# Semaphore lifetime in the bias-table setup stage: five stage-local semaphores allocated by hand, then cleared and returned to the pool

A Trainium2 kernel in raw Bass, reviewed for correctness before it was run.

## The reference

~~~python
import math
import jax
import jax.numpy as jnp
from jax import lax
import numpy as np
D_MODEL = 1024
BATCH = 1
SEQ = 512
DEPTH = 1
DEC_BATCH = 8
DEC_SEQ = 4
PAST_LEN = 256
PAGE_SIZE = 128
HEAD_DIM = 64
N_HEADS_FOX = 8
N_HEADS_DIL = 8
W_FOX = N_HEADS_FOX * HEAD_DIM
W_DIL = N_HEADS_DIL * HEAD_DIM
D_MIX = W_FOX + W_DIL
N_IN = 3 * W_FOX + 3 * W_DIL + N_HEADS_FOX
DIL_CONFIGS = ((128, 1), (512, 4), (2048, 16))
MAX_WINDOW = 2048
Q_BLOCK = 128
N_BUCKETS = 32
MAX_DISTANCE = 2048
N_KEYS = 128
N_EXPERTS = N_KEYS * N_KEYS
PEER_HEADS = 8
PEER_TOPK = 16
D_QUERY = 256
PEER_BLOCK = 256
RMS_EPS = 1e-6
FORGET_BIAS_INIT = 3.0
kernel_name = "hymba_fox_dilated_peer_step"
def rmsnorm(x, g):
    x32 = x.astype(jnp.float32)
    y = x32 * lax.rsqrt(jnp.mean(x32 * x32, axis=-1, keepdims=True) + RMS_EPS)
    return (y * g.astype(jnp.float32)).astype(x.dtype)
def t5_bucket(dist):
    exact = N_BUCKETS // 2
    d32 = jnp.maximum(dist, 1).astype(jnp.float32)
    large = exact + (jnp.log(d32 / exact) / math.log(MAX_DISTANCE / exact) * (N_BUCKETS - exact)).astype(jnp.int32)
    return jnp.where(dist < exact, dist, jnp.minimum(large, N_BUCKETS - 1))
def dilation_bias(rel_bias, window, dil):
    span = window // dil
    dist = jnp.arange(span + 1, dtype=jnp.int32) * dil
    return rel_bias[t5_bucket(dist)].astype(jnp.float32)
def split_projection(xn, w_in, b_f):
    z = xn @ w_in
    lead = z.shape[:-1]
    cuts = [W_FOX, 2 * W_FOX, 3 * W_FOX, 3 * W_FOX + W_DIL, 3 * W_FOX + 2 * W_DIL, 3 * W_FOX + 3 * W_DIL]
    qa, ka, va, qb, kb, vb, fz = jnp.split(z, cuts, axis=-1)
    fox = lambda t: t.reshape(*lead, N_HEADS_FOX, HEAD_DIM)
    dil = lambda t: t.reshape(*lead, N_HEADS_DIL, HEAD_DIM)
    logf = jax.nn.log_sigmoid(fz.astype(jnp.float32) + b_f.astype(jnp.float32))
    return fox(qa), fox(ka), fox(va), dil(qb), dil(kb), dil(vb), logf
def fox_prompt(q, k, v, logf):
    b, s, h, dh = q.shape
    nb = s // Q_BLOCK
    scale = dh ** -0.5
    k32 = k.astype(jnp.float32)
    v32 = v.astype(jnp.float32)
    cum_t = jnp.cumsum(logf, axis=1).transpose(0, 2, 1)
    q_blocks = q.reshape(b, nb, Q_BLOCK, h, dh).transpose(1, 0, 2, 3, 4)
    c_blocks = cum_t.reshape(b, h, nb, Q_BLOCK).transpose(2, 0, 1, 3)
    k_pos = jnp.arange(s)
    def block(args):
        qi, ci, bi = args
        sc = jnp.einsum("bqhd,bkhd->bhqk", qi.astype(jnp.float32), k32) * scale
        sc = sc + ci[..., :, None] - cum_t[:, :, None, :]
        q_pos = bi * Q_BLOCK + jnp.arange(Q_BLOCK)
        sc = jnp.where(k_pos[None, :] <= q_pos[:, None], sc, -jnp.inf)
        p = jax.nn.softmax(sc, axis=-1)
        return jnp.einsum("bhqk,bkhd->bqhd", p, v32)
    o = lax.map(block, (q_blocks, c_blocks, jnp.arange(nb)))
    return o.transpose(1, 0, 2, 3, 4).reshape(b, s, h, dh)
def fox_sample(q, k_new, v_new, logf_new, k_past, v_past, logf_past):
    past = k_past.shape[1]
    n_new = q.shape[1]
    scale = q.shape[-1] ** -0.5
    q32 = q.astype(jnp.float32)
    cum = jnp.cumsum(jnp.concatenate([logf_past.astype(jnp.float32), logf_new], axis=1), axis=1).transpose(0, 2, 1)
    sc = jnp.concatenate([
        jnp.einsum("bqhd,bkhd->bhqk", q32, k_past.astype(jnp.float32)),
        jnp.einsum("bqhd,bkhd->bhqk", q32, k_new.astype(jnp.float32))], axis=-1) * scale
    sc = sc + cum[:, :, past:, None] - cum[:, :, None, :]
    q_pos = past + jnp.arange(n_new)
    k_pos = jnp.arange(past + n_new)
    sc = jnp.where(k_pos[None, :] <= q_pos[:, None], sc, -jnp.inf)
    p = jax.nn.softmax(sc, axis=-1)
    return (jnp.einsum("bhqk,bkhd->bqhd", p[..., :past], v_past.astype(jnp.float32))
            + jnp.einsum("bhqk,bkhd->bqhd", p[..., past:], v_new.astype(jnp.float32)))
def dilated_prompt_branch(q, k, v, bias, window, dil):
    b, s, h, dh = q.shape
    span = window // dil
    n = s // dil
    nb = -(-n // Q_BLOCK)
    n_pad = nb * Q_BLOCK
    def residue(t):
        return t.reshape(b, n, dil, h, dh).transpose(0, 2, 1, 3, 4)
    qr = jnp.pad(residue(q), ((0, 0), (0, 0), (0, n_pad - n), (0, 0), (0, 0)))
    qr = qr.reshape(b, dil, nb, Q_BLOCK, h, dh).astype(jnp.float32)
    def key_windows(t):
        tr = jnp.pad(residue(t), ((0, 0), (0, 0), (Q_BLOCK, n_pad - n), (0, 0), (0, 0)))
        tr = tr.reshape(b, dil, nb + 1, Q_BLOCK, h, dh)
        return jnp.concatenate([tr[:, :, :-1], tr[:, :, 1:]], axis=3).astype(jnp.float32)
    kw = key_windows(k)
    vw = key_windows(v)
    sc = jnp.einsum("brcqhd,brckhd->brchqk", qr, kw) * dh ** -0.5
    i = jnp.arange(Q_BLOCK)[:, None]
    j = jnp.arange(2 * Q_BLOCK)[None, :]
    dist = Q_BLOCK + i - j
    band = (dist >= 0) & (dist <= span)
    real = (jnp.arange(nb)[:, None, None] >= 1) | (j >= Q_BLOCK)[None]
    mask = band[None] & real
    sc = sc + bias[jnp.clip(dist, 0, span)].transpose(2, 0, 1)
    sc = jnp.where(mask[:, None], sc, -jnp.inf)
    m = jnp.max(sc, axis=-1, keepdims=True)
    p = jnp.exp(sc - m)
    den = jnp.sum(p, axis=-1)
    o = jnp.einsum("brchqk,brckhd->brcqhd", p / den[..., None], vw)
    lse = (m[..., 0] + jnp.log(den)).transpose(0, 1, 2, 4, 3)
    o = o.reshape(b, dil, n_pad, h, dh)[:, :, :n].transpose(0, 2, 1, 3, 4).reshape(b, s, h, dh)
    lse = lse.reshape(b, dil, n_pad, h)[:, :, :n].transpose(0, 2, 1, 3).reshape(b, s, h)
    return o, lse
def combine_dilations(outs, lses):
    w = jax.nn.softmax(jnp.stack(lses, axis=0), axis=0)
    return jnp.sum(w[..., None] * jnp.stack(outs, axis=0), axis=0)
def dilated_prompt(q, k, v, rel_bias):
    outs, lses = [], []
    for window, dil in DIL_CONFIGS:
        o, l = dilated_prompt_branch(q, k, v, dilation_bias(rel_bias, window, dil), window, dil)
        outs.append(o)
        lses.append(l)
    return combine_dilations(outs, lses)
def dilated_sample(q, k_ext, v_ext, n_buf, rel_bias):
    n_new = q.shape[1]
    dh = q.shape[-1]
    q32 = q.astype(jnp.float32)
    outs, lses = [], []
    for window, dil in DIL_CONFIGS:
        span = window // dil
        idx = n_buf + jnp.arange(n_new)[:, None] - jnp.arange(span + 1)[None, :] * dil
        valid = idx >= 0
        idx = jnp.maximum(idx, 0)
        kg = jnp.take(k_ext, idx, axis=1).astype(jnp.float32)
        vg = jnp.take(v_ext, idx, axis=1).astype(jnp.float32)
        sc = jnp.einsum("bqhd,bqjhd->bhqj", q32, kg) * dh ** -0.5
        sc = sc + dilation_bias(rel_bias, window, dil).T[:, None, :]
        sc = jnp.where(valid, sc, -jnp.inf)
        m = jnp.max(sc, axis=-1, keepdims=True)
        p = jnp.exp(sc - m)
        den = jnp.sum(p, axis=-1)
        outs.append(jnp.einsum("bhqj,bqjhd->bqhd", p / den[..., None], vg))
        lses.append((m[..., 0] + jnp.log(den)).transpose(0, 2, 1))
    return combine_dilations(outs, lses)
def merge_heads(o_fox, o_dil, g_fox, g_dil, w_out, dtype):
    lead = o_fox.shape[:-2]
    y = jnp.concatenate([rmsnorm(o_fox.reshape(*lead, W_FOX), g_fox),
                         rmsnorm(o_dil.reshape(*lead, W_DIL), g_dil)], axis=-1)
    return (y.astype(dtype) @ w_out).astype(dtype)
def peer(xn, w_query, sub_keys, u_tab, v_tab):
    lead = xn.shape[:-1]
    x2 = xn.reshape(-1, D_MODEL)
    t = x2.shape[0]
    nblk = -(-t // PEER_BLOCK)
    xb = jnp.pad(x2, ((0, nblk * PEER_BLOCK - t), (0, 0))).reshape(nblk, PEER_BLOCK, D_MODEL)
    half = D_QUERY // 2
    k1 = sub_keys[0].astype(jnp.float32)
    k2 = sub_keys[1].astype(jnp.float32)
    def block(xt):
        q = (xt @ w_query).astype(jnp.float32).reshape(PEER_BLOCK, PEER_HEADS, D_QUERY)
        s1 = jnp.einsum("thc,nc->thn", q[..., :half], k1)
        s2 = jnp.einsum("thc,nc->thn", q[..., half:], k2)
        v1, i1 = lax.top_k(s1, PEER_TOPK)
        v2, i2 = lax.top_k(s2, PEER_TOPK)
        cand = (v1[..., :, None] + v2[..., None, :]).reshape(PEER_BLOCK, PEER_HEADS, PEER_TOPK * PEER_TOPK)
        cidx = (i1[..., :, None] * N_KEYS + i2[..., None, :]).reshape(PEER_BLOCK, PEER_HEADS, PEER_TOPK * PEER_TOPK)
        top, pos = lax.top_k(cand, PEER_TOPK)
        eidx = jnp.take_along_axis(cidx, pos, axis=-1)
        g = jax.nn.softmax(top, axis=-1)
        hid = jnp.einsum("thkd,td->thk", u_tab[eidx].astype(jnp.float32), xt.astype(jnp.float32))
        a = g * jax.nn.gelu(hid, approximate=False)
        return jnp.einsum("thk,thkd->td", a, v_tab[eidx].astype(jnp.float32))
    out = lax.map(block, xb).reshape(nblk * PEER_BLOCK, D_MODEL)[:t]
    return out.reshape(*lead, D_MODEL).astype(xn.dtype)
def setup_inputs(seed: int = 0) -> dict:
    key = jax.random.key(seed)
    ks = jax.random.split(key, 24)
    f32 = jnp.float32
    n_pages = PAST_LEN // PAGE_SIZE
    n_used = DEC_BATCH * n_pages
    n_pool = n_used + max(1, n_used // 4)
    win_buf = min(MAX_WINDOW, PAST_LEN)
    def nrm(k, shape, scale):
        return jax.random.normal(k, shape, f32) * scale
    return {
        "x_prompt": nrm(ks[0], (BATCH, SEQ, D_MODEL), 1.0),
        "x_sample": nrm(ks[1], (DEC_BATCH, DEC_SEQ, D_MODEL), 1.0),
        "cache_k_fox": nrm(ks[2], (DEPTH, n_pool, PAGE_SIZE, N_HEADS_FOX, HEAD_DIM), 1.0),
        "cache_v_fox": nrm(ks[3], (DEPTH, n_pool, PAGE_SIZE, N_HEADS_FOX, HEAD_DIM), 1.0),
        "cache_logf_fox": jax.nn.log_sigmoid(FORGET_BIAS_INIT + nrm(ks[4], (DEPTH, n_pool, PAGE_SIZE, N_HEADS_FOX), 1.0)),
        "cache_k_win": nrm(ks[5], (DEPTH, DEC_BATCH, win_buf, N_HEADS_DIL, HEAD_DIM), 1.0),
        "cache_v_win": nrm(ks[6], (DEPTH, DEC_BATCH, win_buf, N_HEADS_DIL, HEAD_DIM), 1.0),
        "page_table": jax.random.permutation(ks[7], n_pool)[:n_used].reshape(DEC_BATCH, n_pages).astype(jnp.int32),
        "g_attn": 1.0 + nrm(ks[8], (DEPTH, D_MODEL), 0.02),
        "w_in": nrm(ks[9], (DEPTH, D_MODEL, N_IN), D_MODEL ** -0.5),
        "b_fgate": FORGET_BIAS_INIT + nrm(ks[10], (DEPTH, N_HEADS_FOX), 0.1),
        "g_out_fox": 1.0 + nrm(ks[11], (DEPTH, W_FOX), 0.02),
        "g_out_dil": 1.0 + nrm(ks[12], (DEPTH, W_DIL), 0.02),
        "w_out": nrm(ks[13], (DEPTH, D_MIX, D_MODEL), D_MIX ** -0.5),
        "rel_bias": nrm(ks[14], (N_BUCKETS, N_HEADS_DIL), 0.5),
        "g_ffn": 1.0 + nrm(ks[15], (DEPTH, D_MODEL), 0.02),
        "w_query": nrm(ks[16], (DEPTH, D_MODEL, PEER_HEADS * D_QUERY), D_MODEL ** -0.5),
        "sub_keys": nrm(ks[17], (DEPTH, 2, N_KEYS, D_QUERY // 2), (D_QUERY // 2) ** -0.5),
        "u_experts": nrm(ks[18], (DEPTH, N_EXPERTS, D_MODEL), D_MODEL ** -0.5),
        "v_experts": nrm(ks[19], (DEPTH, N_EXPERTS, D_MODEL), (PEER_HEADS * PEER_TOPK) ** -0.5),
        "g_final": 1.0 + nrm(ks[20], (D_MODEL,), 0.02),
    }
def reference(x_prompt, x_sample, cache_k_fox, cache_v_fox, cache_logf_fox, cache_k_win, cache_v_win,
              page_table, g_attn, w_in, b_fgate, g_out_fox, g_out_dil, w_out, rel_bias, g_ffn,
              w_query, sub_keys, u_experts, v_experts, g_final):
    hp = x_prompt
    hs = x_sample
    n_dec = x_sample.shape[0]
    win_prompt = min(MAX_WINDOW, x_prompt.shape[1])
    n_buf = cache_k_win.shape[2]
    kfp, vfp, lfp, kfs, vfs, lfs, kwp, vwp, kws, vws = [], [], [], [], [], [], [], [], [], []
    for l in range(DEPTH):
        qa, ka, va, qb, kb, vb, lf = split_projection(rmsnorm(hp, g_attn[l]), w_in[l], b_fgate[l])
        o_fox = fox_prompt(qa, ka, va, lf)
        o_dil = dilated_prompt(qb, kb, vb, rel_bias)
        hp = hp + merge_heads(o_fox, o_dil, g_out_fox[l], g_out_dil[l], w_out[l], hp.dtype)
        hp = hp + peer(rmsnorm(hp, g_ffn[l]), w_query[l], sub_keys[l], u_experts[l], v_experts[l])
        kfp.append(ka)
        vfp.append(va)
        lfp.append(lf)
        kwp.append(kb[:, -win_prompt:])
        vwp.append(vb[:, -win_prompt:])
        qa, ka, va, qb, kb, vb, lf = split_projection(rmsnorm(hs, g_attn[l]), w_in[l], b_fgate[l])
        k_past = cache_k_fox[l][page_table].reshape(n_dec, -1, N_HEADS_FOX, HEAD_DIM)
        v_past = cache_v_fox[l][page_table].reshape(n_dec, -1, N_HEADS_FOX, HEAD_DIM)
        lf_past = cache_logf_fox[l][page_table].reshape(n_dec, -1, N_HEADS_FOX)
        o_fox = fox_sample(qa, ka, va, lf, k_past, v_past, lf_past)
        o_dil = dilated_sample(qb, jnp.concatenate([cache_k_win[l], kb], axis=1),
                               jnp.concatenate([cache_v_win[l], vb], axis=1), n_buf, rel_bias)
        hs = hs + merge_heads(o_fox, o_dil, g_out_fox[l], g_out_dil[l], w_out[l], hs.dtype)
        hs = hs + peer(rmsnorm(hs, g_ffn[l]), w_query[l], sub_keys[l], u_experts[l], v_experts[l])
        kfs.append(ka)
        vfs.append(va)
        lfs.append(lf)
        kws.append(kb)
        vws.append(vb)
    y_prompt = rmsnorm(hp, g_final)
    y_sample = rmsnorm(hs, g_final)
    return (y_prompt, y_sample,
            jnp.stack(kfp), jnp.stack(vfp), jnp.stack(lfp),
            jnp.stack(kfs), jnp.stack(vfs), jnp.stack(lfs),
            jnp.stack(kwp), jnp.stack(vwp),
            jnp.stack(kws), jnp.stack(vws))
_drawn_inputs = setup_inputs
def setup_inputs(seed=0):
    import zlib
    import numpy as np
    out = dict(_drawn_inputs(seed))
    spreads = {}
    factors = {'g_out_fox': 16.925, 'g_out_dil': 17.678, 'g_ffn': 30.288, 'g_final': 8.715}
    for name, (base, spread) in spreads.items():
        noise = np.random.default_rng([zlib.crc32(name.encode()), seed]).standard_normal(out[name].shape)
        drawn = base * np.exp(spread * noise) if base else spread * noise
        out[name] = jnp.asarray(drawn.astype(out[name].dtype))
    for name, factor in factors.items():
        out[name] = (out[name] * factor).astype(out[name].dtype)
    return out
~~~

## The kernel before

This version passed the check below.

Parts that the change does not touch are left out, as marked.

~~~python
import math
import numpy as np
import concourse.bass as bass
from concourse import mybir
from contextlib import ExitStack
F32 = mybir.dt.float32
F32R = mybir.dt.float32r
U32 = mybir.dt.uint32
ACT = mybir.ActivationFunctionType
ALU = mybir.AluOpType
AX = mybir.AxisListType
P = 128
D = 1024
KD = D // P
SEQ, DEC_B, DEC_S, PAST = 512, 8, 4, 256
PAGE = 128
NS = DEC_B * DEC_S
NT = SEQ + NS
TT = SEQ // P + 1
NTP = TT * P
HALF = NT // 2
HD, NH = 64, 8
PAIRS = NH
NBK = 32
NEG = -1.0e30
EPS = 1e-6
NK = 128
TOPK = 16
DIST = SEQ + P
SCALE8 = HD ** 0.5
TD = SEQ - P
TDT = TD // P
CH = 32
NCH = TD // CH
GT = 4
NG = NK // GT
NSLOT = NH * TOPK
SG = P // NS
SR = NSLOT // SG
ROW = SG + 1
def rows(t):
    return P if t < TT - 1 else NS
def build(nc, A, O):
    ctx = ExitStack()
    persistent = ExitStack()
    def sem(name):
        return ctx.enter_context(nc.semaphore(name))
    def sb(stack, name, shape, dt=F32, side="left"):
        return stack.enter_context(nc.sbuf_tensor(name, shape, dt, side=side))
    def ps(stack, name, shape):
        return stack.enter_context(nc.psum_tensor(name, shape, F32))
    bias_dram = nc.dram_tensor("bias_rows", (2 * NH, DIST), F32, kind="Internal").ap()
    tile_dram = nc.dram_tensor("bias_tiles", (2 * NH, P, SEQ), F32, kind="Internal").ap()
    cum_dram = nc.dram_tensor("cum_rows", (2 * NH, SEQ), F32, kind="Internal").ap()
    logf_dram = nc.dram_tensor("logf_rows", (NH, NT), F32, kind="Internal").ap()
    gate_dram = nc.dram_tensor("gate_matrix", (NCH, P, NK, CH), F32, kind="Internal").ap()
    gelu_dram = nc.dram_tensor("hidden_values", (NK, P, TD), F32, kind="Internal").ap()
    with ctx:
# ... lines 59 to 64 left out
        NORM_SEMS = ("loaded", "cleared", "squared", "meaned", "rooted", "inverted", "scaled", "turned", "gained",
# ... lines 66 to 68 left out
        def norm_stage(tag, src, parts, gamma_dram, hi, lo, first_loads=None, rows_out=None):
            W = D // parts
            with ExitStack() as st:
                gamma = sb(st, tag + "_gamma", [P, KD])
                ssq = sb(st, tag + "_ssq", [P, TT, parts])
                rstd = sb(st, tag + "_rstd", [P, TT, parts])
                rsq_tmp = sb(st, tag + "_rsq", [P, TT, parts])
                sq = sb(st, tag + "_sq", [P, D])
                xs = sb(st, tag + "_xs", [P, 2, D])
                full = sb(st, tag + "_full", [P, 2, KD, P])
                tp = [ps(st, f"{tag}_tp{i}", [P, KD, P]) for i in range(2)]
                loaded, cleared, squared, meaned, rooted, inverted, scaled, turned, gained, split_hi, split_lo, chain = (
                    norm_sems[n] for n in NORM_SEMS)
                base = dict(norm_ends)
                n_loads = 0 if first_loads is None else first_loads[0]
                block = st.enter_context(nc.Block())
                @block.sync
                def _(sp):
                    sp.dma_start(gamma[:], gamma_dram).then_inc(loaded, 16)
                    if first_loads is not None:
                        first_loads[1](sp, loaded)
                @block.gpsimd
                def _(pool):
                    if hi.shape[2] > NT:
                        nc.gpsimd.memset(hi[:, :, NT:].bitcast(F32), 0.0).then_inc(cleared, 1)
                        nc.gpsimd.memset(lo[:, :, NT:].bitcast(F32), 0.0).then_inc(cleared, 1)
                def split(act, t):
                    r = rows(t)
                    act.wait_ge(gained, base["gained"] + t + 1)
                    nc.scalar.activation(hi[:, :, t * P:t * P + r], full[:, t % 2, :, :r], ACT.Copy).then_inc(split_hi, 1)
                @block.scalar
                def _(act):
                    act.wait_ge(loaded, base["loaded"] + 16 * (1 + n_loads))
                    act.wait_ge(meaned, base["meaned"] + 1)
                    for t in range(TT):
                        r = rows(t)
                        for g in range(parts):
                            if t or g:
                                act.wait_ge(squared, base["squared"] + t * parts + g)
                            nc.scalar.activation(sq[:r, g * W:(g + 1) * W], src[:r, t, g * W:(g + 1) * W], ACT.Square,
                                                 accum_out=ssq[:r, t, g:g + 1]).then_inc(squared, 1)
                    act.wait_ge(meaned, base["meaned"] + 2)
                    nc.scalar.activation(rstd[:], ssq[:], ACT.Sqrt).then_inc(rooted, 1)
                    act.wait_ge(inverted, base["inverted"] + 1)
                    for t in range(TT):
                        r = rows(t)
                        if t >= 2:
                            act.wait_ge(turned, base["turned"] + t - 1)
                        for g in range(parts):
                            nc.scalar.activation(xs[:r, t % 2, g * W:(g + 1) * W], src[:r, t, g * W:(g + 1) * W],
                                                 ACT.Copy, scale=ssq[:r, t, g:g + 1]).then_inc(scaled, 1)
                        if t >= 1:
                            split(act, t - 1)
                    split(act, TT - 1)
                @block.tensor
                def _(pe):
                    for t in range(TT):
                        r = rows(t)
                        pe.wait_ge(scaled, base["scaled"] + parts * (t + 1))
                        if t >= 2:
                            pe.wait_ge(gained, base["gained"] + t - 1)
                        for k in range(KD):
                            last = nc.tensor.transpose(tp[t % 2][:, k, :r], xs[:r, t % 2, k * P:(k + 1) * P], ident[:r, :r])
                        last.then_inc(turned, 1)
                @block.vector
                def _(dve):
                    nc.vector.memset(ssq[:], 1.0).then_inc(meaned, 1)
                    dve.wait_ge(squared, base["squared"] + TT * parts)
                    nc.vector.tensor_scalar(ssq[:], ssq[:], 1.0 / W, EPS, ALU.mult, ALU.add).then_inc(meaned, 1)
                    dve.wait_ge(rooted, base["rooted"] + 1)
                    rsqrt_refined(dve, ssq, rstd, rsq_tmp, chain, base["chain"]).then_inc(inverted, 1)
                    if rows_out is not None:
                        dve.wait_ge(inverted, base["inverted"] + 1)
                        rows_out(dve, ssq)
                    for t in range(TT):
                        r = rows(t)
                        dve.wait_ge(turned, base["turned"] + t + 1)
                        if t >= 2:
                            dve.wait_ge(split_hi, base["split_hi"] + t - 1)
                            dve.wait_ge(split_lo, base["split_lo"] + t - 1)
                        nc.vector.tensor_tensor(full[:, t % 2, :, :r], tp[t % 2][:, :, :r],
                                                gamma[:].unsqueeze(2).broadcast_to([P, KD, r]), ALU.mult).then_inc(gained, 1)
                        dve.wait_ge(split_hi, base["split_hi"] + t + 1)
                        nc.vector.tensor_tensor(lo[:, :, t * P:t * P + r], full[:, t % 2, :, :r],
                                                hi[:, :, t * P:t * P + r].bitcast(F32), ALU.subtract).then_inc(split_lo, 1)
                for n, total in zip(NORM_SEMS, (16 * (1 + n_loads), 2 * (hi.shape[2] > NT), TT * parts, 2, 1, 1, TT * parts,
                                                TT, TT, TT, TT, 4)):
                    norm_ends[n] += total
        def rsqrt_refined(dve, x, root, tmp, chain, start=0):
            count = [start]
            def link(ins):
                count[0] += 1
                ins.then_inc(chain, 1)
                dve.wait_ge(chain, count[0])
            link(nc.vector.reciprocal(root[:], root[:]))
            link(nc.vector.tensor_tensor(tmp[:], root[:], root[:], ALU.mult))
            link(nc.vector.tensor_tensor(tmp[:], tmp[:], x[:], ALU.mult))
            link(nc.vector.tensor_scalar(tmp[:], tmp[:], -0.5, 1.5, ALU.mult, ALU.add))
            return nc.vector.tensor_tensor(x[:], root[:], tmp[:], ALU.mult)
        def mm3(out, a_hi, a_lo, b_hi, b_lo, first, last):
            nc.tensor.matmul(out, a_hi, b_hi, start=first, stop=False)
            nc.tensor.matmul(out, a_hi, b_lo, start=False, stop=False)
            return nc.tensor.matmul(out, a_lo, b_hi, start=False, stop=last)
        def token_rows_product(st, tag, xhi, xlo, w, wld, w_dram, w_tiles, evacuate):
            CW = 256
            whi = sb(st, tag + "_whi", [P, 2, KD, CW], F32R)
            wlo = sb(st, tag + "_wlo", [P, 2, KD, CW], F32R)
            acc = [ps(st, f"{tag}_acc{t}", [P, CW]) for t in range(TT)]
            hi_done, lo_done, mm_done, out_done = (sem(f"{tag}_{n}") for n in ("hi_done", "lo_done", "mm_done", "out_done"))
            def on_sync(sp):
                for chunk in range(2, w_tiles):
                    sp.wait_ge(lo_done, chunk - 1)
                    sp.dma_start(w[:, chunk % 2], w_dram[chunk]).then_inc(wld[chunk % 2], 16)
            def on_scalar(act, chunks=range(w_tiles)):
                for chunk in chunks:
                    act.wait_ge(wld[chunk % 2], 16 * (chunk // 2 + 1))
                    if chunk >= 2:
                        act.wait_ge(mm_done, (chunk - 1) * TT)
                    nc.scalar.activation(whi[:, chunk % 2], w[:, chunk % 2], ACT.Copy).then_inc(hi_done, 1)
            def split_lo(dve, chunk):
                dve.wait_ge(hi_done, chunk + 1)
                nc.vector.tensor_tensor(wlo[:, chunk % 2], w[:, chunk % 2], whi[:, chunk % 2].bitcast(F32),
                                        ALU.subtract).then_inc(lo_done, 1)
            def first_on_vector(dve):
                dve.sem_inc(out_done, TT)
                split_lo(dve, 0)
                split_lo(dve, 1)
            def on_vector(dve):
                for chunk in range(w_tiles):
                    for t in range(TT):
                        if t == 2 and 1 <= chunk < w_tiles - 1:
                            split_lo(dve, chunk + 1)
                        dve.wait_ge(mm_done, chunk * TT + t + 1)
                        evacuate(t, chunk, acc[t]).then_inc(out_done, 1)
            def on_tensor(pe):
                with pe.Fori(0, w_tiles // 2) as j:
                    for u in range(2):
                        pe.wait_ge(lo_done, 2 * j + u + 1)
                        for t in range(TT):
                            pe.wait_ge(out_done, (2 * j + u) * TT + t + 1)
                            for k in range(KD):
                                last = mm3(acc[t][:], xhi[:, k, t * P:(t + 1) * P], xlo[:, k, t * P:(t + 1) * P],
                                           whi[:, u, k], wlo[:, u, k], k == 0, k == KD - 1)
                            last.then_inc(mm_done, 1)
            return on_sync, on_scalar, first_on_vector, on_vector, on_tensor
        with ExitStack() as st:
            onehot = sb(st, "onehot", [NBK + 2, DIST])
            relw = sb(st, "relw", [NBK + 2, 2 * NH])
            brow = sb(st, "brow", [2 * NH, DIST])
            zrow = sb(st, "zrow", [NH, SEQ])
            bp = ps(st, "bp", [2 * NH, DIST])
            t_ld, t_clr, t_mm, t_ev, t_out = (sem("t_" + n) for n in ("ld", "clr", "mm", "ev", "out"))
            block = st.enter_context(nc.Block())
            @block.sync
            def _(sp):
                sp.dma_start(ident[:], A["ident"]).then_inc(t_ld, 16)
                sp.dma_start(onehot[:], A["bucket_onehot"]).then_inc(t_ld, 16)
                sp.wait_ge(t_clr, 1)
                sp.dma_start(relw[:NBK, NH:], A["rel_bias"]).then_inc(t_ld, 16)
                sp.dma_start(relw[NBK:, :], A["row_kind"]).then_inc(t_ld, 16)
                sp.dma_start(h[:, 0:TT - 1, :], A["x_prompt"].rearrange("(t p) d -> p t d", p=P)).then_inc(norm_sems["loaded"], 16)
                sp.dma_start(h[:NS, TT - 1, :], A["x_sample"]).then_inc(norm_sems["loaded"], 16)
                sp.wait_ge(t_ev, 2)
                sp.dma_start(bias_dram, brow[:]).then_inc(t_out, 16)
                sp.wait_ge(t_clr, 2)
                sp.dma_start(cum_dram[NH:], zrow[:]).then_inc(t_out, 16)
                sp.wait_ge(t_out, 32)
                diagonals = bass.AP(bias_dram.tensor, P - 1, [[DIST, 2 * NH], [-1, P], [1, SEQ]])
                sp.dma_start(tile_dram, diagonals).then_inc(tiles_done, 16)
            @block.vector
            def _(dve):
                nc.vector.memset(relw[:], 0.0).then_inc(t_clr, 1)
                nc.vector.memset(zrow[:], 0.0).then_inc(t_clr, 1)
                dve.wait_ge(t_mm, 2)
                nc.vector.tensor_scalar(brow[:, :SEQ], bp[:, :SEQ], SCALE8, None, ALU.mult).then_inc(t_ev, 1)
                nc.vector.tensor_scalar(brow[:, SEQ:], bp[:, SEQ:], SCALE8, None, ALU.mult).then_inc(t_ev, 1)
            @block.tensor
            def _(pe):
                pe.wait_ge(t_ld, 64)
                nc.tensor.matmul(bp[:, :SEQ], relw[:], onehot[:, :SEQ], start=True, stop=True).then_inc(t_mm, 1)
                nc.tensor.matmul(bp[:, SEQ:], relw[:], onehot[:, SEQ:], start=True, stop=True).then_inc(t_mm, 1)
        attn = ExitStack()
        qkT = sb(attn, "qkT", [P, 2 * PAIRS, NT])
        v = sb(attn, "v", [P, TT, D])
        proj = ExitStack()
        xhi = sb(proj, "xhi", [P, KD, NTP], F32R)
        xlo = sb(proj, "xlo", [P, KD, NTP], F32R)
        w_qk = sb(proj, "pw", [P, 2, KD, P])
        w_qk_loaded = [sem(f"p_wld{u}") for u in range(2)]
        def load_w_qk(sp, loaded):
            for u in range(2):
                sp.dma_start(w_qk[:, u], A["w_qk"][u]).then_inc(w_qk_loaded[u], 16)
        norm_stage("na", h, 1, A["g_attn"], xhi, xlo, (2, load_w_qk))
        w_early = sb(proj, "pv_w", [P, 2, KD, 256])
        w_loaded = [sem(f"pv_wld{u}") for u in range(2)]
        with ExitStack() as st:
            w = w_qk
            whi = sb(st, "pwhi", [P, 2, KD, P], F32R)
            wlo = sb(st, "pwlo", [P, 2, KD, P], F32R)
            kz = sb(st, "kz", [P, NT])
            kn = sb(st, "kn", [P, TT, P])
            zp = [ps(st, f"zp{i}", [P, 2, SEQ]) for i in range(2)]
            kp = ps(st, "kp", [P, 8, P])
            wld = w_qk_loaded
            hi_done, lo_done, mm_done, ev_done, kt_done, kn_done, k_out = (
                sem("p_" + n) for n in ("hi_done", "lo_done", "mm_done", "ev_done", "kt_done", "kn_done", "k_out"))
            kcopied = sem("p_kcopied")
            kn_free = sem("p_kn_free")
            block = st.enter_context(nc.Block())
            k_outs = ((O["kfp"], O["kfs"]), (O["kwp"], O["kws"]))
            @block.sync
            def _(sp):
                with sp.Fori(0, NH - 1) as m:
                    for u in range(2):
                        sp.wait_ge(lo_done, 2 * m + u + 3)
                        sp.dma_start(w[:, u], A["w_qk"][2 * m + 2 + u]).then_inc(wld[u], 16)
                for u in range(2):
                    sp.dma_start(w_early[:, u], A["w_v"][u]).then_inc(w_loaded[u], 16)
            @block.scalar
            def _(act):
                act.sem_inc(ev_done, 2)
                def split(m, u):
                    act.wait_ge(wld[u], 16 * m + 16)
                    act.wait_ge(mm_done, 2 * m + u + 1)
                    nc.scalar.activation(whi[:, u], w[:, u], ACT.Copy).then_inc(hi_done, 1)
                def turn(m, last):
                    split(m, 1)
                    act.wait_ge(mm_done, 2 * m + 3)
                    nc.scalar.activation(qkT[:, 2 * m, :].rearrange("p (a b) -> p a b", a=2),
                                         zp[0][:, :, :HALF], ACT.Copy).then_inc(ev_done, 1)
                    if not last:
                        split(m + 1, 0)
                    act.wait_ge(mm_done, 2 * m + 4)
                    act.wait_ge(kt_done, m + 1)
                    act.wait_ge(kcopied, m + 1)
                    nc.scalar.activation(kz[:].rearrange("p (a b) -> p a b", a=2),
                                         zp[1][:, :, :HALF], ACT.Copy).then_inc(ev_done, 1)
                split(0, 0)
                with act.Fori(0, NH - 1) as m:
                    turn(m, False)
                turn(NH - 1, True)
            @block.vector
            def _(dve):
                dve.sem_inc(lo_done, 2)
                dve.sem_inc(kn_done, 1)
                dve.sem_inc(kcopied, 1)
                def split(m, u):
                    dve.wait_ge(hi_done, 2 * m + u + 1)
                    nc.vector.tensor_tensor(wlo[:, u], w[:, u], whi[:, u].bitcast(F32), ALU.subtract).then_inc(lo_done, 1)
                def turn(m, last):
                    split(m, 1)
                    if not last:
                        split(m + 1, 0)
                    dve.wait_ge(ev_done, 2 * m + 4)
                    nc.vector.tensor_copy(qkT[:, 2 * m + 1, :], kz[:]).then_inc(kcopied, 1)
                    dve.wait_ge(kt_done, m + 2)
                    dve.wait_ge(kn_free, m + 1)
                    nc.vector.tensor_copy(kn[:, 0:TT - 1], kp[:, 0:TT - 1])
                    nc.vector.tensor_copy(kn[:NS, TT - 1], kp[:NS, TT - 1]).then_inc(kn_done, 1)
                split(0, 0)
                with dve.Fori(0, NH - 1) as m:
                    turn(m, False)
                turn(NH - 1, True)
            @block.tensor
            def _(pe):
                pe.sem_inc(mm_done, 2)
                pe.sem_inc(kt_done, 1)
                def product(m, u):
                    pe.wait_ge(lo_done, 2 * m + u + 3)
                    pe.wait_ge(ev_done, 2 * m + u + 1)
                    for k in range(KD):
                        for f in range(2):
                            last = mm3(zp[u][:, f, :HALF], whi[:, u, k], wlo[:, u, k],
                                       xhi[:, k, f * HALF:(f + 1) * HALF], xlo[:, k, f * HALF:(f + 1) * HALF],
                                       k == 0, k == KD - 1)
                    last.then_inc(mm_done, 1)
                def turn_k(m):
                    pe.wait_ge(ev_done, 2 * m + 4)
                    pe.wait_ge(kn_done, m + 1)
                    for t in range(TT):
                        r = rows(t)
                        last = nc.tensor.transpose(kp[:r, t, :], kz[:, t * P:t * P + r], ident[:])
                    last.then_inc(kt_done, 1)
                product(0, 0)
                with pe.Fori(0, NH - 1) as m:
                    product(m, 1)
                    product(m + 1, 0)
                    turn_k(m)
                product(NH - 1, 1)
                turn_k(NH - 1)
            @block.gpsimd
            def _(pool):
                pool.sem_inc(kn_free, 1)
                for kind in range(2):
                    prompt_out, sample_out = k_outs[kind]
                    with pool.Fori(0, NH // 2) as j:
                        m = kind * (NH // 2) + j
                        pool.wait_ge(kn_done, m + 2)
                        pool.dma_start(prompt_out.rearrange("(t p) (c n) -> c p t n", p=P, n=P)[j], kn[:, 0:TT - 1]).then_inc(k_out, 16)
                        pool.dma_start(sample_out.rearrange("t (c n) -> c t n", n=P)[j], kn[:NS, TT - 1]).then_inc(k_out, 16)
                        pool.wait_ge(k_out, 32 * m + 32)
                        pool.sem_inc(kn_free, 1)
                pool.wait_ge(k_out, 32 * NH)
        with ExitStack() as st:
            def keep_v(t, chunk, acc):
                return nc.vector.tensor_copy(v[:, t, bass.ds(chunk * 256, 256)], acc[:])
            on_sync, on_scalar, first_on_vector, on_vector, on_tensor = token_rows_product(st, "pv", xhi, xlo, w_early, w_loaded, A["w_v"], 4, keep_v)
            wf = sb(st, "wf", [P, KD, NH])
            bf = sb(st, "bf", [NH, 1])
            gz, ga, ge, gu, gl, gd, gw = (sb(st, "g" + n, [NH, NT]) for n in ("z", "a", "e", "u", "l", "d", "w"))
            logf = sb(st, "logf", [NH, NT])
            cum = sb(st, "cum", [NH, SEQ])
            lf = sb(st, "lf", [P, TT, NH])
            zf = ps(st, "zf", [NH, 2, SEQ])
            lp = ps(st, "lp", [P, TT, NH])
            f_ld, f_mm, f_act, f_dve, f_tr, f_out = (sem("f_" + n) for n in ("ld", "mm", "act", "dve", "tr", "out"))
            block = st.enter_context(nc.Block())
            @block.sync
            def _(sp):
                sp.dma_start(wf[:], A["w_f"]).then_inc(f_ld, 16)
                sp.dma_start(bf[:], A["b_f"]).then_inc(f_ld, 16)
                sp.wait_ge(f_dve, 10)
                sp.dma_start(logf_dram, logf[:]).then_inc(f_out, 16)
                sp.dma_start(cum_dram[:NH], cum[:]).then_inc(f_out, 16)
                on_sync(sp)
                sp.wait_ge(f_dve, 11)
                sp.dma_start(O["lfp"].rearrange("(t p) h -> p t h", p=P), lf[:, 0:TT - 1]).then_inc(f_out, 16)
                sp.dma_start(O["lfs"], lf[:NS, TT - 1]).then_inc(f_out, 16)
                sp.wait_ge(f_out, 64)
            @block.scalar
            def _(act):
                on_scalar(act, range(2))
# ... lines 401 to 457 left out
        NPG = PAST // PAGE
        GB = 4
        UC = PAST + NS
# ... lines 461 to 465 left out
        T = sb(paged, "T", [P, 4, UC])
        lg = sb(paged, "lg", [P, 2, PAST + DEC_S])
        newmask = sb(paged, "newmask", [P, DEC_S])
        names = ("pt", "consts", "clear", "lg", "dil", "scan", "T", "qd", "s_mm", "l", "e", "t_mm", "et", "pv",
                 "r", "om", "os", "oev")
        sam = {n: sem("s_" + n) for n in names}
# ... lines 472 to 476 left out
        with ExitStack() as st:
# ... lines 478 to 481 left out
            L = sb(st, "L", [P, 2, SEQ])
            negm = sb(st, "negm", [P, 2])
            E = sb(st, "E", [P, 2, SEQ])
            ET = sb(st, "ET", [P, 2, 4, P])
            den = sb(st, "den", [P, 2, 4])
            rden = sb(st, "rden", [P, 2, 4])
            S = [ps(st, f"S{i}", [P, SEQ]) for i in range(2)]
            TP = [ps(st, f"TP{i}", [P, 4, P]) for i in range(2)]
            OP = [ps(st, f"OP{i}", [P, 4, HD]) for i in range(2)]
            stg = [sem(f"a_stg{u}") for u in range(2)]
            s_mm, l_done, e_done, t_mm2, t_ev2, pv_mm, r_done, o_ev, one = (
                sem("a_" + n) for n in ("s_mm", "l_done", "e_done", "t_mm", "t_ev", "pv_mm", "r_done", "o_ev", "one"))
            block = st.enter_context(nc.Block())
            QB = TT - 1
# ... lines 496 to 645 left out
        with ExitStack() as st:
# ... lines 647 to 649 left out
            L = sb(st, "sL", [P, 2, UC])
            E = sb(st, "sE", [P, 2, UC])
            ET = sb(st, "sET", [P, 2, NPG + 1, P])
# ... lines 653 to 656 left out
            S = [ps(st, f"sS{i}", [P, UC]) for i in range(2)]
            TP = [ps(st, f"sTP{i}", [P, NPG + 1, P]) for i in range(2)]
            OP = [ps(st, f"sOP{i}", [P, 512]) for i in range(2)]
            OS = [ps(st, f"sOS{i}", [NS, 512]) for i in range(2)]
# ... lines 661 to 674 left out
            def _(dve):
# ... lines 676 to 701 left out
                for i in range(4):
                    if i + 1 < 4:
                        logits(i + 1)
                    dve.wait_ge(s["t_mm"], i + 1)
                    if i >= 2:
                        dve.wait_ge(s["pv"], i - 1)
# ... lines 708 to 718 left out
            def _(act):
                for i in range(4):
                    act.wait_ge(s["l"], i + 1)
                    if i >= 2:
                        act.wait_ge(s["t_mm"], i - 1)
                    nc.scalar.activation(E[:, i % 2], L[:, i % 2], ACT.Exp, bias=negm[:, i:i + 1], scale=-1.0,
                                         accum_out=den[:, i:i + 1]).then_inc(s["e"], 1)
# ... lines 726 to 729 left out
            def _(pe):
# ... lines 731 to 751 left out
                for i, (kind, g) in enumerate(units):
# ... lines 753 to 757 left out
                    for b in range(NPG):
                        nc.tensor.transpose(TP[i % 2][:, b], E[:, i % 2, b * P:(b + 1) * P], ident[:])
                    nc.tensor.transpose(TP[i % 2][:NS, NPG], E[:, i % 2, PAST:], ident[:]).then_inc(s["t_mm"], 1)
                    pe.wait_ge(s["et"], i + 1)
                    if i >= 2:
# ... lines 763 to 818 left out
        GG = sb(pick, "GG", [P, TT, P])
# ... lines 820 to 869 left out
        RT = 6
        QX, GX = 4, 4
        NI = NCH // 2
        GTI = (NK - RT * NH - QX - GX) // NI
# ... lines 874 to 877 left out
        TK = TT * TOPK
        with ExitStack() as st:
# ... lines 880 to 887 left out
            XF = sb(st, "XF", [P, 2, TT, TOPK])
# ... lines 889 to 900 left out
            wld = w_q_loaded
            names = ("hi", "lo", "mm", "ev", "smm", "sev", "read", "topk", "exin", "ex", "sum", "chain", "clr")
            s = {n: sem("q_" + n) for n in names}
            s["c"] = keys_loaded
# ... lines 905 to 960 left out
            def _(act):
                act.sem_inc(s["ev"], 1)
                act.sem_inc(s["sev"], 1)
                act.sem_inc(gelu_done, 2)
                act.sem_inc(ge_stored[0], 16)
                act.sem_inc(ge_stored[1], 16)
                act.wait_ge(s["clr"], 1)
                def split(n, u, j):
                    act.wait_ge(wld[u], 16 * j + 16)
                    act.wait_ge(s["mm"], n + 1)
                    nc.scalar.activation(whi[:, u], w[:, u], ACT.Copy).then_inc(s["hi"], 1)
                def turn(j, last):
                    for u in range(2):
                        n = 2 * j + u
                        act.wait_ge(s["mm"], n + 3)
                        act.wait_ge(s["smm"], n + 1)
                        nc.scalar.activation(qT[:, u].rearrange("p (a b) -> p a b", a=2), zp[:, :, :HALF],
                                             ACT.Copy).then_inc(s["ev"], 1)
                        u_split_hi(act, RT * j + 2 + u, u)
                        hidden_gelu(act, RT * j + u, u)
# ... lines 981 to 1002 left out
            def _(pe):
                pe.sem_inc(s["mm"], 2)
                pe.sem_inc(s["smm"], 2)
                pe.sem_inc(h_mm, 2)
                pe.wait_ge(s["c"], 32)
                with pe.Fori(0, NH) as j:
                    for u in range(2):
                        n = 2 * j + u
                        pe.wait_ge(s["lo"], n + 3)
                        pe.wait_ge(s["ev"], n + 1)
                        for k in range(KD):
                            for f in range(2):
                                last = mm3(zp[:, f, :HALF], whi[:, u, k], wlo[:, u, k],
                                           x2hi[:, k, f * HALF:(f + 1) * HALF], x2lo[:, k, f * HALF:(f + 1) * HALF],
                                           k == 0, k == KD - 1)
                        last.then_inc(s["mm"], 1)
                        hidden_product(pe, RT * j + u, u)
                        pe.wait_ge(s["ev"], n + 2)
                        pe.wait_ge(s["sev"], n + 1)
                        for t in range(TT):
# ... lines 1023 to 1031 left out
            def _(dve):
                nc.vector.memset(sc[:], 0.0).then_inc(s["clr"], 1)
                nc.vector.memset(eidx[:, SR:], 0)
                dve.sem_inc(s["read"], 1)
                dve.wait_ge(s["c"], 32)
                LINKS = 14
# ... lines 1038 to 1118 left out
        with ExitStack() as st:
            slotT = sb(st, "slotT", [P, 3, TD])
            chunkT = sb(st, "chunkT", [P, 2, 3, CH])
            RING, AHEAD = 4, 2
# ... lines 1123 to 1128 left out
            tp = gp[0][:].rearrange("p a n -> p (a n)")[:, :TD]
            names = ("tr", "trev", "cut", "oh", "mm", "ev", "part", "x2p", "tab", "idx", "dot", "hrow", "act")
            s = {n: sem("g_" + n) for n in names}
            stored = [sem(f"g_stored{u}") for u in range(2)]
            block = st.enter_context(nc.Block())
            GR = CH // 4
            groups = [(u, r) for u in range(2) for r in range(GR)]
            N2 = 2 * GR
            RJ = 5
# ... lines 1138 to 1148 left out
            def _(pe):
                for i, src in enumerate((I1, I2, GG)):
# ... lines 1151 to 1154 left out
                    last.then_inc(s["tr"], 1)
                pe.sem_inc(s["mm"], RING)
                with pe.Fori(0, NI) as j:
                    def group(i):
                        pe.wait_ge(s["oh"], j * N2 + i + 1)
                        pe.wait_ge(s["ev"], j * N2 + i + 1)
                        for k in range(4):
                            last = nc.tensor.matmul(gp[i % 2][:, k], oh[:, i % RING, k], og[:, i % RING, k], start=True, stop=True)
                        last.then_inc(s["mm"], 1)
                    interleave(lambda i, part: hidden_product(pe, G0 + GTI * j + i, i % 2, (part,)), group)
                for e in range(GX):
# ... lines 1166 to 1199 left out
            def _(dve):
# ... lines 1201 to 1208 left out
                dve.sem_inc(s["part"], 2)
                dve.sem_inc(s["ev"], 2)
                dve.wait_ge(s["x2p"], 2)
                def build_one_hots(j, i):
                    u, r = groups[i]
                    if r == 0:
                        dve.wait_ge(s["cut"], 2 * j + u + 1)
                    dve.wait_ge(s["mm"], j * N2 + i + 1)
                    for k in range(4):
                        col = lambda q: chunkT[:, u, q, 4 * r + k:4 * r + k + 1]
# ... lines 1219 to 1268 left out
            def _(act):
# ... lines 1270 to 1277 left out
                with act.Fori(0, NI) as j:
# ... lines 1279 to 1283 left out
                    def store(j, u):
                        act.wait_ge(s["ev"], j * N2 + (u + 1) * GR + 2)
                        act.dma_start(gate_dram[2 * j + u], gst[:, u]).then_inc(stored[u], 16)
                    def group(i):
# ... lines 1288 to 1290 left out
                        if r == 0:
                            act.wait_ge(stored[u], 16 * j + 16)
                        act.wait_ge(s["mm"], j * N2 + i + RING + 1)
                        nc.scalar.activation(gst[:, u, :, 4 * r:4 * r + 4].rearrange("p i t -> p t i"), gp[i % 2][:],
                                             ACT.Copy).then_inc(s["ev"], 1)
                    interleave(tile, group)
                    store(j, 1)
# ... lines 1298 to 1321 left out
        with ExitStack() as st:
# ... lines 1323 to 1336 left out
            BT = 16
            NB = NK // BT
            BR = 4
# ... lines 1340 to 1468 left out
        with ExitStack() as st:
# ... lines 1470 to 1475 left out
            tp = ps(st, "ftp", [P, 2, SEQ])
            s = dict(ld=norm_sems["loaded"], tr=norm_sems["turned"], sq=norm_sems["squared"], ms=norm_sems["meaned"],
                     root=norm_sems["rooted"], inv=norm_sems["inverted"], scaled=norm_sems["scaled"], y=norm_sems["gained"],
                     chain=norm_sems["chain"], sum=sem("n_sum"), out=sem("n_out"))
            e = dict(ld=norm_ends["loaded"], tr=norm_ends["turned"], sq=norm_ends["squared"], ms=norm_ends["meaned"],
                     root=norm_ends["rooted"], inv=norm_ends["inverted"], scaled=norm_ends["scaled"], y=norm_ends["gained"],
                     chain=norm_ends["chain"])
# ... lines 1483 to 1490 left out
            def _(dve):
# ... lines 1492 to 1498 left out
                rsqrt_refined(dve, ssq, root, rtmp, s["chain"], e["chain"]).then_inc(s["inv"], 1)
                dve.wait_ge(s["ld"], e["ld"] + 16)
                for t in range(TT):
                    r = rows(t)
# ... lines 1503 to 1521 left out
            def _(sp):
                sp.dma_start(gf[:], A["g_final"].broadcast_to([P, D])).then_inc(s["ld"], 16)
                sp.wait_ge(s["y"], e["y"] + TT - 1)
                sp.dma_start(O["y_prompt"].rearrange("(t p) d -> p t d", p=P), y[:, 0:TT - 1]).then_inc(s["out"], 16)
# ... lines 1526 to 1557 left out
def kernel(**inputs):
# ... lines 1559 to 1564 left out
    F = NH * HD
# ... lines 1566 to 1572 left out
    arrays = {
# ... lines 1574 to 1589 left out
        "slot_sum": np.tile(np.eye(NS, dtype=np.float32), (SG, 1)),
# ... lines 1591 to 1594 left out
        "iota": np.tile(np.arange(P, dtype=np.float32), (P, 1)),
# ... lines 1596 to 1602 left out
    A = {k[3:]: nc.dram_tensor(k, a.shape, mybir.dt.from_np(a.dtype), kind="ExternalInput").ap() for k, a in arrays.items()}
    O = {k: nc.dram_tensor("out_" + k, shape, F32, kind="ExternalOutput").ap() for k, shape in outs.items()}
# ... lines 1605 to 1614 left out
~~~

## The change

The setup stage that builds the relative-bias rows uses five semaphores that nothing needs afterwards. The change allocates them directly instead of tying them to the kernel-wide `ctx`. Once the stage's block has closed, it zeroes them and gives their numbers back so that later stages can reuse them. The work inside the block is unchanged.

~~~diff
--- before.py
+++ after.py
@@ -216,9 +216,9 @@
             relw = sb(st, "relw", [NBK + 2, 2 * NH])
             brow = sb(st, "brow", [2 * NH, DIST])
             zrow = sb(st, "zrow", [NH, SEQ])
             bp = ps(st, "bp", [2 * NH, DIST])
-            t_ld, t_clr, t_mm, t_ev, t_out = (sem("t_" + n) for n in ("ld", "clr", "mm", "ev", "out"))
+            t_ld, t_clr, t_mm, t_ev, t_out = (nc.alloc_semaphore(name="t_" + n) for n in ("ld", "clr", "mm", "ev", "out"))
             block = st.enter_context(nc.Block())
             @block.sync
             def _(sp):
                 sp.dma_start(ident[:], A["ident"]).then_inc(t_ld, 16)
@@ -246,8 +246,9 @@
             def _(pe):
                 pe.wait_ge(t_ld, 64)
                 nc.tensor.matmul(bp[:, :SEQ], relw[:], onehot[:, :SEQ], start=True, stop=True).then_inc(t_mm, 1)
                 nc.tensor.matmul(bp[:, SEQ:], relw[:], onehot[:, SEQ:], start=True, stop=True).then_inc(t_mm, 1)
+        nc.clear_and_free_semaphores([t_ld, t_clr, t_mm, t_ev, t_out])
         attn = ExitStack()
         qkT = sb(attn, "qkT", [P, 2 * PAIRS, NT])
         v = sb(attn, "v", [P, TT, D])
         proj = ExitStack()
~~~

## The check

The check is the build for the chip, then a run in the instruction-level simulator with its race detector on. The run must end, and the outputs must be finite and agree with the reference within bounds. The ways it can end:

A. it passes
B. a data race: two accesses to the same memory (SBUF, PSUM or DRAM) that nothing orders, a PSUM bank conflict among them
C. a semaphore race: a wait that different increments can meet, or an increment or clear that is not ordered with a wait and can change what the wait sees
D. deadlock or hang: instructions wait on each other for ever, whether the build finds the cycle, the simulator stops, or the run times out
E. NaN or inf turns up in an output or on the way
F. wrong values: finite, but they differ from the reference by more than the check allows
G. a read of memory that was never written or still holds another tile's data, or an access out of bounds
H. the build refuses the kernel: no space, an operand or instruction that the hardware rules do not allow, or a check of the builder such as low-precision accumulation
I. the chip stops the program with an error

## The review, before the run

Only the lifetime of `t_ld`, `t_clr`, `t_mm`, `t_ev` and `t_out` changes. No tile, bank, shape or arithmetic moves, so the questions are what precedes the clear and what may follow it.

**Before the clear: counts inside the block.**
- `t_ld`: four DMAs (`ident`, `onehot`, two into `relw`) give 64, and the tensor engine runs `pe.wait_ge(t_ld, 64)`. The two `h` loads count on `norm_sems["loaded"]`.
- `t_clr`: two memsets, and sync waits for 1 and then 2.
- `t_mm`: two matmuls, and vector waits for 2.
- `t_ev`: two evacuations, and sync waits for 2.
- `t_out`: two DMAs give 32, and sync waits for 32 before the diagonal DMA. That DMA signals `tiles_done`, which is not cleared.

Every increment to the five is therefore consumed by a wait. No late DMA completion can land on a cleared number.

The call stands after the `with`, so the Block has closed. The passing version already has an all-engine join there. The SBUF of `onehot` and `relw` is given up at that point. The clear is ordered after all old waits and increments.

**After the clear: the weak side.** `nc.clear_and_free_semaphores([...])` does two things at different times. During the build, the five numbers become free at once. At run time, the clear is an instruction in one engine's stream, presumably GpSimd's. Nothing in the new text makes the other four engines wait for it. No barrier follows the call, and opening the next `nc.Block()` does not show itself to be one.

The next allocation is `w_qk_loaded = [sem(f"p_wld{u}") for u in range(2)]`. If the allocator hands out freed numbers first, `p_wld0` and `p_wld1` take two of the five. Their first increments come in the very next block: sync issues the `gamma` load, then `load_w_qk` runs `sp.dma_start(w_qk[:, u], A["w_qk"][u]).then_inc(w_qk_loaded[u], 16)`. Sync waits for nothing before these DMAs. The clear on one engine and the +16 from sync's DMA on the same physical semaphore are then unordered.

If the clear lands late, it erases some or all of the 16. The scalar engine's `act.wait_ge(wld[u], 16 * m + 16)` in the projection stage would then stay short. By timing this is unlikely. The clear follows the join directly, while a DMA has a fixed cost of about 2 µs in the Trainium skill's "DMA: Bandwidth & Descriptors". That page also says that on the sync queue the unused engines' share of the 16 is posted at once, which narrows the margin for transfers using few engines. Values would probably be right, but a detector working from ordering would still object.

The join closing `norm_stage` orders the clear before the scalar engine's wait, but not before the increment. Later reuses (`pv_wld`, the `p_` group) come after that join and are safe.

**Other suspicions.**
- Semaphore capacity: the change only lowers the peak.
- Double release: the five no longer enter `ctx`, so they are freed once.
- In-flight work: the diagonal DMA and `h` loads use kernel-wide semaphores outside the list.
- Norm accounting: two `h` loads plus `gamma` give 48, matching `16 * (1 + n_loads)` with `n_loads` 2.
- Builder: both new calls should exist and take this form; a refusal is possible but improbable.
- Data, NaN, bounds and numerics: unchanged.

The least trustworthy place is between the clear and `load_w_qk`. The change passes only if the allocator prefers unused numbers, the call or block entry joins all engines, or the detector ignores a clear against a later increment. A join of all engines after the clear would close the question.

A 0.25, B 0.02, C 0.64, D 0.03, E 0.005, F 0.01, G 0.005, H 0.03, I 0.01

Forecast: C

## The result

The version failed with a semaphore race.

~~~text
SemaphoreRace: SP (I-97) increments semaphore 114:p_wld0 from 0 to 16 but is not ordered after Pool (I-92), which cleared it: on hardware the increment may land before that and be discarded.
~~~

## The repair

A later version passed the same check. Against the failing version:

~~~diff
--- before.py
+++ after.py
@@ -242,18 +242,19 @@
                 dve.wait_ge(t_mm, 2)
                 nc.vector.tensor_scalar(brow[:, :SEQ], bp[:, :SEQ], SCALE8, None, ALU.mult).then_inc(t_ev, 1)
                 nc.vector.tensor_scalar(brow[:, SEQ:], bp[:, SEQ:], SCALE8, None, ALU.mult).then_inc(t_ev, 1)
             @block.tensor
             def _(pe):
                 pe.wait_ge(t_ld, 64)
                 nc.tensor.matmul(bp[:, :SEQ], relw[:], onehot[:, :SEQ], start=True, stop=True).then_inc(t_mm, 1)
                 nc.tensor.matmul(bp[:, SEQ:], relw[:], onehot[:, SEQ:], start=True, stop=True).then_inc(t_mm, 1)
         nc.clear_and_free_semaphores([t_ld, t_clr, t_mm, t_ev, t_out])
+        nc.all_engine_barrier()
         attn = ExitStack()
         qkT = sb(attn, "qkT", [P, 2 * PAIRS, NT])
         v = sb(attn, "v", [P, TT, D])
         proj = ExitStack()
         xhi = sb(proj, "xhi", [P, KD, NTP], F32R)
         xlo = sb(proj, "xlo", [P, KD, NTP], F32R)
         w_qk = sb(proj, "pw", [P, 2, KD, P])
         w_qk_loaded = [sem(f"p_wld{u}") for u in range(2)]
         def load_w_qk(sp, loaded):
~~~

## Why

The fault lies in what follows `nc.clear_and_free_semaphores([t_ld, t_clr, t_mm, t_ev, t_out])`. The call gives the five numbers back while the kernel is being built. At run time it is a clear in one engine's stream, which the tool names as Pool (I-92). In the failing version no line between it and the first DMAs of the next block makes SP wait for that clear.

The next semaphores allocated in the printed code are `w_qk_loaded = [sem(f"p_wld{u}") for u in range(2)]`. The message shows that `p_wld0` was given number 114, which Pool (I-92) had cleared. The new call is the only clear the change adds, and the version without it passed. So 114 must be one of the five returned numbers.

The order of events is this:

1. The setup block closes and Pool comes to its clear.
2. SP enters the block of `norm_stage`. It issues `sp.dma_start(gamma[:], gamma_dram).then_inc(loaded, 16)` and then calls `load_w_qk`, with no wait before either.
3. The DMA `sp.dma_start(w_qk[:, u], A["w_qk"][u]).then_inc(w_qk_loaded[u], 16)` with `u` equal to 0 raises semaphore 114 from 0 to 16.

No semaphore or join leads from step 1's clear to step 3. In the simulated run the count went from 0 to 16, so no wrong value is reported. The detector objects to the missing order, because the clear could come second and discard the increment.

Had the count been lost, the projection stage would stop. Its scalar engine begins with `split(0, 0)`, which waits for 16 on `wld[0]`. Without it `hi_done` stays at 0, so the vector engine cannot raise `lo_done` from its starting 2 to 3. The tensor engine and SP's first reload in that stage both wait for 3. The lost 16 would never be made up. That outcome is not run.

The repair adds one line, `nc.all_engine_barrier()`, directly after the clear. SP must now meet Pool at a join that Pool reaches only after clearing, so every later increment of a reused number is ordered after the clear. This cures the ordering itself and does not merely silence the check. It covers all five numbers, whichever later stages receive them.

The half before the clear needed nothing. The counts inside the block are complete, and the repair adds no join between the block's end and the clear, yet it passed. The switch from `sem(...)` to `nc.alloc_semaphore(...)` makes the early release possible, but it is unchanged in the repair and is not itself wrong. The `h` and `gamma` loads count on semaphores outside the list and play no part.

Returning the five to `ctx`, as in the passing version, would also remove the fault, at the price of holding five numbers to the end.

The evidence does not settle which of the five held 114, nor whether `p_wld1` also took a cleared number. Only one race is reported, and a second may stand behind it.

## On a chip

It could do harm: the tool states that on hardware the increment may land before the clear and be discarded, and by the code's counts the projection stage would then wait for ever on `wld[0]`. It would probably be rare, since the clear directly follows the end of the setup block while the Trainium skill's "DMA: Bandwidth & Descriptors" gives a DMA about 2 µs of fixed cost. No chip run is shown.

## The review in hindsight

The review was right, down to the semaphore. The deciding step was to separate the two times of the call: "During the build, the five numbers become free at once. At run time, the clear is an instruction in one engine's stream". It then looked for the first increment that could fall on a reused number, and found that sync "waits for nothing before these DMAs".

It also avoided a tempting escape. It saw that the join closing `norm_stage` orders the clear before the scalar engine's wait, and noted that this does not order it before the increment.

The three conditions it set for a pass were whether the allocator reuses freed numbers, whether the call or the block's entry joins the engines, and whether the detector checks a clear against a later increment. The message settles each against a pass.

One thing was left unfinished. It said the scalar engine's wait would "stay short" but did not follow that wait through `hi_done` and `lo_done` to a full stop of the projection stage.

## What to carry to other kernels

When a change clears semaphores and returns their numbers in mid-kernel, check both sides of the clear: old waits and increments must end before it, and the increments and waits of a new owner must be ordered after it. A join before the clear does nothing for the second half. Find each later allocation that may take a returned number, with its first increments and waits, and look hardest at a DMA issued without any wait. A barrier after the clear removed the race here.
